# A change to a kernel

A Trainium2 kernel in Tile. Each change is traced through the code before it is run; then its result is given, and at the end why.

## The inputs

From the reference program:

~~~python
D_MODEL = 1024
BATCH = 1
SEQ = 512
DEPTH = 2
N_META = 16
S5_GROUP = 16
S5_GROUPS = D_MODEL // S5_GROUP
S5_STATE = 64
N_HEADS = 16
HEAD_DIM = D_MODEL // N_HEADS
D_FF = ((8 * D_MODEL + 3 * 256 - 1) // (3 * 256)) * 256
Q_BLOCK = 128
N_A_LAYERS = DEPTH // 2
N_B_LAYERS = DEPTH - N_A_LAYERS
RMS_EPS = 1e-6
DT_MIN = 1e-3
DT_MAX = 1e-1
kernel_name = "s5_yoco_stickbreaking_hybrid"
_drawn_inputs = setup_inputs
def setup_inputs(seed: int = 0) -> dict:
    key = jax.random.key(seed)
    ks = jax.random.split(key, 24)
    f32 = jnp.float32
    G, P, C = S5_GROUPS, S5_STATE, S5_GROUP
    HD = N_HEADS * HEAD_DIM
    x = jax.random.normal(ks[0], (BATCH, SEQ, D_MODEL), f32)
    meta_tokens = jax.random.normal(ks[1], (N_META, D_MODEL), f32)
    norm_mix = 1.0 + 0.02 * jax.random.normal(ks[2], (DEPTH, D_MODEL), f32)
    norm_ffn = 1.0 + 0.02 * jax.random.normal(ks[3], (DEPTH, D_MODEL), f32)
    n_idx = jnp.arange(P, dtype=f32)
    s5_a_re = -0.5 + 0.01 * jax.random.normal(ks[4], (N_A_LAYERS, G, P), f32)
    s5_a_im = math.pi * n_idx + 0.01 * jax.random.normal(ks[5], (N_A_LAYERS, G, P), f32)
    s5_log_dt = jax.random.uniform(ks[6], (N_A_LAYERS, G), f32, math.log(DT_MIN), math.log(DT_MAX))
    s5_b_re = jax.random.normal(ks[7], (N_A_LAYERS, G, P, C), f32) * (2 * C) ** -0.5
    s5_b_im = jax.random.normal(ks[8], (N_A_LAYERS, G, P, C), f32) * (2 * C) ** -0.5
    s5_c_re = jax.random.normal(ks[9], (N_A_LAYERS, G, C, P), f32) * P ** -0.5
    s5_c_im = jax.random.normal(ks[10], (N_A_LAYERS, G, C, P), f32) * P ** -0.5
    s5_d = jax.random.normal(ks[11], (N_A_LAYERS, D_MODEL), f32)
    s5_w_glu = jax.random.normal(ks[12], (N_A_LAYERS, D_MODEL, 2 * D_MODEL), f32) * D_MODEL ** -0.5
    norm_kv = 1.0 + 0.02 * jax.random.normal(ks[13], (D_MODEL,), f32)
    w_kv = jax.random.normal(ks[14], (D_MODEL, 2 * HD), f32) * D_MODEL ** -0.5
    w_q = jax.random.normal(ks[15], (N_B_LAYERS, D_MODEL, HD), f32) * D_MODEL ** -0.5
    w_o = jax.random.normal(ks[16], (N_B_LAYERS, HD, D_MODEL), f32) * HD ** -0.5
    w_ffn_in = jax.random.normal(ks[17], (DEPTH, D_MODEL, 2 * D_FF), f32) * D_MODEL ** -0.5
    w_ffn_out = jax.random.normal(ks[18], (DEPTH, D_FF, D_MODEL), f32) * D_FF ** -0.5
    norm_final = 1.0 + 0.02 * jax.random.normal(ks[19], (D_MODEL,), f32)
    return {"x": x, "meta_tokens": meta_tokens, "norm_mix": norm_mix, "norm_ffn": norm_ffn,
            "s5_a_re": s5_a_re, "s5_a_im": s5_a_im, "s5_log_dt": s5_log_dt,
            "s5_b_re": s5_b_re, "s5_b_im": s5_b_im, "s5_c_re": s5_c_re, "s5_c_im": s5_c_im,
            "s5_d": s5_d, "s5_w_glu": s5_w_glu, "norm_kv": norm_kv, "w_kv": w_kv,
            "w_q": w_q, "w_o": w_o, "w_ffn_in": w_ffn_in, "w_ffn_out": w_ffn_out,
            "norm_final": norm_final}
def setup_inputs(seed=0):
    import zlib
    import numpy as np
    out = dict(_drawn_inputs(seed))
    spreads = {}
    factors = {'norm_mix': 5.137,
     'norm_ffn': 2.989,
     's5_a_re': 8.0,
     'norm_kv': 4.878,
     'norm_final': 2.846}
    for name, (base, spread) in spreads.items():
        noise = np.random.default_rng([zlib.crc32(name.encode()), seed]).standard_normal(out[name].shape)
        drawn = base * np.exp(spread * noise) if base else spread * noise
        out[name] = __import__('jax').numpy.asarray(drawn.astype(out[name].dtype))
    for name, factor in factors.items():
        out[name] = (out[name] * factor).astype(out[name].dtype)
    return out
~~~

## The kernel

This version passes the check below. Parts that the changes do not touch are left out, as marked.

~~~python
import math
from contextlib import ExitStack
import numpy as np
import concourse.bass as bass
import concourse.tile as tile
from concourse import mybir
from concourse._compat import with_exitstack
F32 = mybir.dt.float32
F32R = mybir.dt.float32r
BF16 = mybir.dt.bfloat16
I32 = mybir.dt.int32
ACTF = mybir.ActivationFunctionType
ALU = mybir.AluOpType
PSUM = bass.MemoryType.PSUM
DRAM = bass.MemoryType.DRAM
D = 1024
KD = D // 128
NTOK = 528
NREAL = 512
T = 8
NCH = NTOK // T
NG = 64
NPAIR = NG // 2
NST = 64
CH = 16
NH = 16
AHEAD = 2
SQB = 6
PADW = (T - 1) * CH
GLU1 = (2, 2, 2, 3, 3, 3, 4, 4, 5, 5, 5, 6, 7)
FILLS = {3: (3, 3), 4: (5, 4), 5: (4, 4), 6: (5, 5), 7: (2, 3), 8: (2, 4), 9: (2, 5)}
N1F = len(GLU1)
PAIRS = (6, 0, 4, 1, 3, 2, 5, 7)
HD = 64
DFF = 2816
KF = DFF // 128
EPS = 1e-6
MAGIC = 12582912.0
G_MIX0, G_FFN0, G_KV, G_MIX1, G_FFN1, G_FIN, G_D = range(7)
OFF = {0: 0, 1: 128, 2: 256, 3: 384}
@with_exitstack
def trunk_kernel(ctx, tc, xu, xn, prm, octp, gvec, c_id, c_rev, c_i16, c_blk, c_mask,
# ... lines 43 to 45 left out
    base = ctx.enter_context(tc.tile_pool(name="base", bufs=1))
    raw_p = ctx.enter_context(tc.tile_pool(name="wraw", bufs=3))
    wh_p = ctx.enter_context(tc.tile_pool(name="wh", bufs=3))
    wl_p = ctx.enter_context(tc.tile_pool(name="wl", bufs=3))
    rs_p = ctx.enter_context(tc.tile_pool(name="rs", bufs=1))
    x_p = ctx.enter_context(tc.tile_pool(name="xs", bufs=1))
    dram = ctx.enter_context(tc.tile_pool(name="dram", bufs=1, space=DRAM))
    h = [base.tile([128, NTOK], F32, tag=f"h{k}", name=f"h{k}") for k in range(KD)]
    gv = base.tile([128, 7, KD], F32, tag="gv", name="gv")
    ident = base.tile([128, 128], F32, tag="ident", name="ident")
    ones = base.tile([128, 128], F32, tag="ones", name="ones")
    epsc = base.tile([128, 1], F32, tag="epsc", name="epsc")
    steps = []
    def add_w(src, n, kt):
        for f in range(n):
            k0 = 0
            while k0 < kt:
                nk = min(8, kt - k0)
                steps.append((src, f, k0, nk))
                k0 += nk
# ... lines 66 to 80 left out
    def w_load(n):
        while state["load"] <= min(n, len(steps) - 1):
            i = state["load"]
            src, f, k0, nk = steps[i]
            r = raw_p.tile([128, 8, 128], F32, tag="raw", name=f"raw{i}")
            sp.dma_start(out=r[:, 0:nk, :], in_=src[f, :, k0 * 128:(k0 + nk) * 128].rearrange("p (k m) -> p k m", m=128))
            raws[i] = r
            state["load"] += 1
    def w_split(n):
        while state["split"] <= min(n, len(steps) - 1):
# ... lines 91 to 96 left out
            else:
                wh = wh_p.tile([128, 8, 128], F32R, tag="wh", name=f"wh{i}")
                wl = wl_p.tile([128, 8, 128], F32R, tag="wl", name=f"wl{i}")
# ... lines 100 to 103 left out
    def w_next(ahead=AHEAD):
        i = state["use"]
        w_split(i + ahead)
        state["use"] += 1
        return splits.pop(i), steps[i][3], steps[i][2]
    def mm_steps(ps, xh, xl, cols, first=True, last=True, split_at=0, by_bank=False):
        (wh, wl), nk, k0 = w_next(AHEAD if split_at == 0 else AHEAD - 1)
        for k in range(nk):
# ... lines 112 to 121 left out
            yield
    def mm_tile(ps, xh, xl, cols, first=True, last=True):
        for _ in mm_steps([ps[:, 0], ps[:, 1]], xh, xl, cols, first, last):
            pass
    COLS_A = [(0, 0, 264), (1, 264, 264)]
    def x_tiles(n, lo=0, hi=KD, pre="x"):
        a = [x_p.tile([128, n], F32R, tag=f"{pre}h{k}", name=f"xh{k}") for k in range(lo, hi)]
        b = [x_p.tile([128, n], F32R, tag=f"{pre}l{k}", name=f"xl{k}") for k in range(lo, hi)]
        return a, b
    def split_x(k, xh, xl, n, gain):
        if gain is None:
            act.activation(out=xh[k], in_=h[k][:, 0:n], func=ACTF.Copy)
            dve.tensor_tensor(out=xl[k], in0=h[k][:, 0:n], in1=xh[k], op=ALU.subtract)
        else:
            g = gv[:, gain, k:k + 1]
            act.activation(out=xh[k], in_=h[k][:, 0:n], func=ACTF.Copy, scale=g)
            dve.scalar_tensor_tensor(out=xl[k], in0=h[k][:, 0:n], scalar=g, in1=xh[k], op0=ALU.mult, op1=ALU.subtract)
    def ssq_add(k, ssq, n, first):
        e = pool
        if first:
            e.tensor_tensor(out=ssq, in0=h[k][:, 0:n], in1=h[k][:, 0:n], op=ALU.mult)
        else:
            sq = rs_p.tile([128, NTOK], F32, tag="sq", name="sq")
            e.tensor_tensor(out=sq[:, 0:n], in0=h[k][:, 0:n], in1=h[k][:, 0:n], op=ALU.mult)
            e.tensor_tensor(out=ssq, in0=ssq, in1=sq[:, 0:n], op=ALU.add)
    def new_ssq(n):
        t = rs_p.tile([128, NTOK], F32, tag="ssq", name="ssq")
        return t[:, 0:n]
    def make_rstd(ps, ssq, n, tmp, mid=None):
        m = n // 2
        r = rs_p.tile([128, NTOK], F32, tag="rstd", name="rstd")
# ... lines 153 to 172 left out
    with ExitStack() as s5x:
        s5 = s5x.enter_context(tc.tile_pool(name="s5", bufs=1))
        psum = s5x.enter_context(tc.tile_pool(name="psA", bufs=3, space=PSUM))
        pstg = s5x.enter_context(tc.tile_pool(name="psS", bufs=1, space=PSUM))
        def bank2(name):
            return psum.tile([128, 2, 512], F32, tag="b2", name=name)
        def bank1(name):
            return pstg.tile([128, 512], F32, tag=name, name=name)
        ct = s5.tile([128, NPAIR, NCH], F32, tag="ct", name="ct")
        st = s5.tile([128, NPAIR, NCH], F32, tag="st", name="st")
        pr = s5.tile([128, 2, T + 1, NPAIR], F32, tag="pr", name="pr")
        y1 = s5.tile([128, T + 1, NPAIR, 2], F32, tag="y1", name="y1")
        y2 = s5.tile([128, T + 1, NPAIR, 2], F32, tag="y2", name="y2")
        m8 = s5.tile([128, NPAIR], F32, tag="m8", name="m8")
        rsu = s5.tile([128, NCH], F32, tag="rsu", name="rsu")
        dg = s5.tile([128, KD, CH], F32, tag="dg", name="dg")
        i16 = s5.tile([128, CH], F32, tag="i16", name="i16")
        phx = s5.tile([128, NCH, 24], I32, tag="parts", name="phx")
        phc = [s5.tile([128, NCH, 8], I32, tag="part3", name="phc0")] + [phx[:, :, 8 * j:8 * j + 8] for j in range(3)]
        pha = s5.tile([128, NCH, 8], F32, tag="part4", name="pha")
        hpi = s5.tile([128, 1], F32, tag="hpi", name="hpi")
        rev = s5.tile([NCH, NCH], F32, tag="rev", name="rev")
        io1 = s5x.enter_context(tc.tile_pool(name="io1", bufs=1))
        io2 = s5x.enter_context(tc.tile_pool(name="io2", bufs=2))
        io3 = s5x.enter_context(tc.tile_pool(name="io3", bufs=3))
        dect = [io1.tile([128, 4, NCH], F32, tag=f"dec{j}", name=f"dec{j}") for j in range(2)]
        for j in range(2):
            pool.memset(dect[j][:, :, 0:1], 0.0)
        opd, uu, ett_, oo, stg, vps, ysbs, es, es_b = {}, {}, {}, {}, {}, {}, {}, {}, {}
        def loads(o):
            p = io3.tile([128, 704], F32, tag="op", name="op")
            sp.dma_start(out=p, in_=octp[o])
            opd[o], uu[o] = p, h[o].rearrange("p (g c) -> p g c", g=8)
        def pb(o, comp):
            return pr[:, comp, 1:T, 4 * o:4 * o + 4].rearrange("p s a -> p a s").unsqueeze(3).to_broadcast([128, 4, T - 1, CH])
        def sc_stage(o):
            sc_ = bank1("sc")
            act.activation(out=sc_[:, 0:256], in_=opd[o][:, 192:448], func=ACTF.Copy)
            stg[o] = sc_
        def e_stage(o):
            p = opd[o]
            sb_ = bank1("sb")
            b_ = sb_[:, 0:128].rearrange("p (e q c) -> p e q c", e=2, q=4)
            dve.tensor_tensor(out=b_, in0=p[:, 0:128].rearrange("p (e q c) -> p e q c", e=2, q=4),
                              in1=p[:, 128:192].rearrange("p (q c) -> p q c", q=4).unsqueeze(1).to_broadcast([128, 2, 4, CH]), op=ALU.mult)
            et = io1.tile([128, 2, 4, T, CH], F32, tag="e", name="e")
            es[o], es_b[o] = et, b_
            n = T - 1
            def vb(e):
                return b_[:, e].unsqueeze(2).to_broadcast([128, 4, n, CH])
            ta = io1.tile([128, 4, n, CH], F32, tag="ta", name="ta")
            tb = io1.tile([128, 4, n, CH], F32, tag="tb", name="tb")
            dve.tensor_tensor(out=et[:, 0, :, 1:], in0=vb(0), in1=pb(o, 0), op=ALU.mult)
            yield
            dve.tensor_tensor(out=ta, in0=vb(1), in1=pb(o, 1), op=ALU.mult)
            pool.tensor_tensor(out=et[:, 0, :, 1:], in0=et[:, 0, :, 1:], in1=ta, op=ALU.subtract)
            yield
            dve.tensor_tensor(out=et[:, 1, :, 1:], in0=vb(0), in1=pb(o, 1), op=ALU.mult)
            yield
            dve.tensor_tensor(out=tb, in0=vb(1), in1=pb(o, 0), op=ALU.mult)
            pool.tensor_tensor(out=et[:, 1, :, 1:], in0=et[:, 1, :, 1:], in1=tb, op=ALU.add)
            yield
        def e_fin(o):
            b_ = es_b.pop(o)
            act.activation(out=es[o][:, :, :, 0, :], in_=b_, func=ACTF.Copy)
        def e_trans(o):
            et = es.pop(o)
            ep = bank2("ep")
            for e in range(2):
                for q in range(4):
                    pe.transpose(ep[:, e, 128 * q:128 * q + 128], et[:, e, q].rearrange("p s c -> p (s c)"), ident)
            ett = io1.tile([128, 2, 4, 128], F32, tag="et", name="et")
            for e in range(2):
                act.activation(out=ett[:, e], in_=ep[:, e].rearrange("p (q m) -> p q m", q=4), func=ACTF.Copy)
            ett_[o] = ett
        def v_mm(o):
            ett, u = ett_.pop(o), uu[o]
            vp = bank2("vp")
            for e in range(2):
                for g in range(8):
                    q, g2 = divmod(g, 2)
                    pe.matmul(vp[64 * g2:64 * g2 + 64, e, q * NCH:(q + 1) * NCH], lhsT=ett[:, e, q, 64 * g2:64 * g2 + 64],
                              rhs=u[:, g, :], start=True, stop=True)
            vps[o] = vp
        def u_stage(o):
            pool.tensor_tensor(out=uu[o], in0=uu[o], in1=rsu.unsqueeze(1).to_broadcast([128, 8, NCH]), op=ALU.mult)
        def dec_stage(o):
            act.activation(out=dect[o % 2][:, :, 1:], in_=m8[:, 4 * o:4 * o + 4].unsqueeze(2).to_broadcast([128, 4, NCH - 1]), func=ACTF.Copy)
        def drain(g):
            for _ in g:
                pass
        def weave(*gens):
            gens = list(gens)
            while gens:
                gens = [g for g in gens if next(g, 0) is None]
        with tc.tile_pool(name="init", bufs=1) as ini:
            def sm(tag, shape=(128, NPAIR), dt=F32):
                return ini.tile(list(shape), dt, tag=tag, name=tag)
# ... lines 271 to 283 left out
            def square(j):
                sq = ini.tile([128, 8, NCH], F32, tag=f"sq{j}", name="sq")
                act.activation(out=sq, in_=h[j].rearrange("p (g c) -> p g c", g=8), func=ACTF.Square)
                sqs.append(sq)
            def fold(j):
                for b in range(2):
                    pe.matmul(rps[:, b, 0:4 * NCH], lhsT=blk, rhs=sqs[j][:, 4 * b:4 * b + 4, :].rearrange("p g c -> p (g c)"),
                              start=(j == 0), stop=(j == KD - 1))
# ... lines 292 to 329 left out
            def ang_chain():
                dve.tensor_scalar(out=kq, in0=ang, scalar1=0.15915494309189535, scalar2=MAGIC, op0=ALU.mult, op1=ALU.add)
                yield
                dve.tensor_scalar(out=kq, in0=kq, scalar1=MAGIC, scalar2=None, op0=ALU.subtract)
                yield
                for c in (-6.28125, -0.0019350051879882812, -3.0199159819e-07):
                    dve.scalar_tensor_tensor(out=ang, in0=kq, scalar=c, in1=ang, op0=ALU.mult, op1=ALU.add)
                    yield
                dve.tensor_scalar(out=ang, in0=ang, scalar1=4294967296.0 / (2 * math.pi), scalar2=2147483520.0, op0=ALU.mult, op1=ALU.min)
                yield
                dve.tensor_scalar(out=ph[:, 1, :], in0=ang, scalar1=-2147483520.0, scalar2=None, op0=ALU.max)
                yield
# ... lines 342 to 345 left out
            def sincos():
                act.activation(out=sn, in_=ph, func=ACTF.Sin, scale=sc)
                act.activation(out=cs, in_=ph, func=ACTF.Abs)
                act.activation(out=cs, in_=cs, func=ACTF.Sin, scale=-sc, bias=hpi)
            def int_powers(p, cnt):
                w = p.shape[2]
                n = 2
                while n < cnt:
                    m = min(n, cnt - n)
                    pool.tensor_tensor(out=p[:, n, :], in0=p[:, n // 2, :], in1=p[:, n // 2, :], op=ALU.add)
                    if m > 1:
                        pool.tensor_tensor(out=p[:, n + 1:n + m, :], in0=p[:, 1:m, :],
                                           in1=p[:, n:n + 1, :].to_broadcast([128, m - 1, w]), op=ALU.add)
                    n += m
# ... lines 360 to 390 left out
            dec_stage(0)
            def tables(j):
                a = slice(8 * j, 8 * j + 8)
                act.activation(out=pha, in_=phc[j], func=ACTF.Abs)
                act.activation(out=ct[:, a], in_=pha.rearrange("p c a -> p a c"), func=ACTF.Sin, scale=-sc, bias=hpi)
                act.activation(out=st[:, a], in_=phc[j].rearrange("p c a -> p a c"), func=ACTF.Sin, scale=sc)
# ... lines 397 to 417 left out
            def f_chain():
                dve.tensor_scalar(out=am1, in0=pr[:, 0, 1, :], scalar1=1.0, scalar2=None, op0=ALU.subtract)
                a_i = pr[:, 1, 1, :]
                yield
                dve.tensor_tensor(out=fr, in0=am1, in1=are, op=ALU.mult)
                dve.tensor_tensor(out=t0, in0=a_i, in1=aim, op=ALU.mult)
                yield
                dve.tensor_tensor(out=fr, in0=fr, in1=t0, op=ALU.add)
                dve.tensor_tensor(out=fi, in0=a_i, in1=are, op=ALU.mult)
                yield
                dve.tensor_tensor(out=fr, in0=fr, in1=den, op=ALU.mult)
                dve.tensor_tensor(out=t0, in0=am1, in1=aim, op=ALU.mult)
                yield
                dve.tensor_tensor(out=fi, in0=fi, in1=t0, op=ALU.subtract)
                yield
                dve.tensor_tensor(out=fi, in0=fi, in1=den, op=ALU.mult)
                yield
            def fb(x):
                return x.unsqueeze(1).to_broadcast([128, T + 1, NPAIR])
            def q_chain():
                yield from f_chain()
                dve.tensor_tensor(out=qr, in0=pr[:, 0], in1=fb(fr), op=ALU.mult)
                yield
                dve.tensor_tensor(out=qt, in0=pr[:, 1], in1=fb(fi), op=ALU.mult)
                dve.tensor_tensor(out=qi, in0=pr[:, 0], in1=fb(fi), op=ALU.mult)
                yield
                dve.tensor_tensor(out=qr, in0=qr, in1=qt, op=ALU.subtract)
                dve.tensor_tensor(out=qt, in0=pr[:, 1], in1=fb(fr), op=ALU.mult)
                yield
                dve.tensor_tensor(out=qi, in0=qi, in1=qt, op=ALU.add)
            qr, qi, qt = (s5.tile([128, T + 1, NPAIR], F32, tag=("part5", "part6", "part4")[j], name=f"q{j}") for j in range(3))
            sc_stage(0)
            def e_rs():
                yield from e_stage(0)
                pool.tensor_copy(phx[:, 1, :], ph[:, T, 8:NPAIR])
                int_powers(phx, NCH)
                e_fin(0)
                yield from rs_chain()
# ... lines 456 to 460 left out
            for c0, c1 in ((0, 4), (4, NPAIR)):
                if c0:
                    tables(0)
                for g2 in range(2):
                    a = slice(64 * g2, 64 * g2 + 64)
                    act.activation(out=y1[0:64, :, c0:c1, g2], in_=qr[a, :, c0:c1], func=ACTF.Copy)
                    act.activation(out=y1[64:128, :, c0:c1, g2], in_=qi[a, :, c0:c1], func=ACTF.Copy, scale=-1.0)
                    act.activation(out=y2[0:64, :, c0:c1, g2], in_=qi[a, :, c0:c1], func=ACTF.Copy, scale=-1.0)
                    act.activation(out=y2[64:128, :, c0:c1, g2], in_=qr[a, :, c0:c1], func=ACTF.Copy, scale=-1.0)
            pool.tensor_tensor(out=dg, in0=i16.unsqueeze(1).to_broadcast([128, KD, CH]), in1=gv[:, G_D, :].unsqueeze(2).to_broadcast([128, KD, CH]), op=ALU.mult)
        oc = s5x.enter_context(tc.tile_pool(name="oct", bufs=1))
        oc2 = s5x.enter_context(tc.tile_pool(name="oct2", bufs=2))
        oc3 = s5x.enter_context(tc.tile_pool(name="oct3", bufs=3))
        mtile = [oc.tile([128, 8, 128], F32, tag=f"m{i}", name=f"m{i}") for i in range(2)]
        stile = [oc.tile([128, 4, 2, NCH + 1], F32, tag=f"s{i}", name=f"s{i}") for i in range(2)]
        zpad = oc.tile([128, PADW], F32, tag="zpad", name="zpad")
        pool.memset(zpad, 0.0)
        rdt = [dram.tile([CH, 8, PADW + T * CH], F32, tag=f"rd{i}", name=f"rd{i}") for i in range(2)]
        for i in range(2):
            sp.dma_start(out=rdt[i][:, :, 0:PADW].rearrange("c g k -> g c k"), in_=zpad)
            pool.memset(stile[i][:, :, :, 0:1], 0.0)
        zh, zl = x_tiles(NTOK)
        def o_stage(o):
            c_ = stg.pop(o)
            n = T + 1
            def xb(i):
                return c_[:, 128 * i:128 + 128 * i].rearrange("p (g c) -> p g c", g=8).unsqueeze(2).to_broadcast([128, 8, n, CH])
            def yb(y):
                return y[:, :, 4 * o:4 * o + 4, :].rearrange("p s q e -> p (q e) s").unsqueeze(3).to_broadcast([128, 8, n, CH])
            ot = oc3.tile([128, 8, n, CH], F32, tag="ot", name="ot")
            to = oc.tile([128, 8, n, CH], F32, tag="to", name="to")
            dve.tensor_tensor(out=ot, in0=xb(0), in1=yb(y1), op=ALU.mult)
            dve.tensor_tensor(out=to, in0=xb(1), in1=yb(y2), op=ALU.mult)
            pool.tensor_tensor(out=ot, in0=ot, in1=to, op=ALU.add)
            oo[o] = ot
        def r_mm(o):
            ot, p = oo[o], opd.pop(o)
            bb = p[:, 448:704].rearrange("p (g c) -> p g c", g=8)
            rp = bank2("rp")[:, 0]
            for q in range(4):
                for g2 in range(2):
                    pe.matmul(rp[32 * q:32 * q + 32, 0:128], lhsT=bb[:, 2 * q + g2, :],
                              rhs=ot[:, 2 * q + g2, 0:T, :].rearrange("p s c -> p (s c)"), start=(g2 == 0), stop=False)
                pe.matmul(rp[32 * q:32 * q + 32, 0:CH], lhsT=ident[:, 32 * q:32 * q + 32], rhs=dg[:, o, :], start=False, stop=True)
            rsb = oc.tile([128, T * CH], F32, tag="rsb", name="rsb")
            act.activation(out=rsb, in_=rp[:, 0:128], func=ACTF.Copy, scale=gv[:, G_MIX0, o:o + 1])
            return rsb
        def m_dma(o, rsb):
            rd = rdt[o % 2]
            sp.dma_start(out=rd[:, :, PADW:].rearrange("c g k -> g c k"), in_=rsb)
            src = bass.AP(rd.tensor, rd.offset, [[CH, T], [8 * (PADW + T * CH), CH], [PADW + T * CH, 8], [1, T * CH]])
            sp.dma_start(out=mtile[o % 2], in_=src)
        def rot(o):
# ... lines 514 to 518 left out
            def t4(tag):
                return oc.tile([128, 2, 4, NCH], F32, tag=tag, name=tag)
# ... lines 521 to 528 left out
            for e in range(2):
                dve.tensor_tensor_scan(out=w[:, e].rearrange("p a c -> p (a c)"), data0=dec.rearrange("p a c -> p (a c)"),
                                       data1=t1[:, e].rearrange("p a c -> p (a c)"), initial=0.0, op0=ALU.mult, op1=ALU.add)
            yield
            t1, t2 = t4("t1"), t4("t2")
            dve.tensor_tensor(out=t1, in0=w, in1=cb, op=ALU.mult)
            dve.tensor_tensor(out=t2, in0=w, in1=sb, op=ALU.mult)
            yield
            s = stile[o % 2]
            for g2 in range(2):
                a = slice(64 * g2, 64 * g2 + 64)
                dve.tensor_tensor(out=s[0:64, :, g2, 1:], in0=t1[a, 0], in1=t2[a, 1], op=ALU.subtract)
                dve.tensor_tensor(out=s[64:128, :, g2, 1:], in0=t1[a, 1], in1=t2[a, 0], op=ALU.add)
        def y_mm(o):
            u, ot, m, s = uu.pop(o), oo.pop(o), mtile[o % 2], stile[o % 2]
            yp = bank2("yp")
            ysb = oc.tile([NCH, T, 8, CH], F32, tag="ysb", name="ysb")
            for b in range(2):
                for g in range(4 * b, 4 * b + 4):
                    q, g2 = divmod(g, 2)
                    yo = yp[0:NCH, b, 128 * (g % 4):128 * (g % 4) + 128]
                    pe.matmul(yo, lhsT=u[:, g, :], rhs=m[:, g, :], start=True, stop=False)
                    pe.matmul(yo, lhsT=s[:, q, g2, 0:NCH], rhs=ot[:, g, 1:, :].rearrange("p s c -> p (s c)"), start=False, stop=True)
            for b in range(2):
                act.activation(out=ysb.rearrange("p t (b g) c -> p b g t c", b=2)[:, b], in_=yp[0:NCH, b].rearrange("p (g t c) -> p g t c", g=4, t=T), func=ACTF.Copy)
            ysbs[o] = ysb
        def z_out(o):
            ysb = ysbs.pop(o)
            zp = bank2("zp")
            for t in range(T - 1, -1, -1):
                s_ = T - 1 - t
                pe.transpose(zp[:, s_ // 4, (s_ % 4) * NCH:(s_ % 4 + 1) * NCH], ysb[:, t].rearrange("p g c -> p (g c)"), rev)
            zf = oc2.tile([128, NCH, T], F32, tag="zf", name="zf")
            for b in range(2):
                act.activation(out=zf.rearrange("p a s -> p s a")[:, 4 * b:4 * b + 4], in_=zp[:, b, 0:4 * NCH].rearrange("p (s a) -> p s a", s=4), func=ACTF.Gelu_apprx_tanh)
            zff = zf.rearrange("p a s -> p (a s)")
            act.activation(out=zh[o], in_=zff, func=ACTF.Copy)
            zfs[o] = zff
        def z_low(o):
            dve.tensor_tensor(out=zl[o], in0=zfs.pop(o), in1=zh[o], op=ALU.subtract)
        part, big = [], []
        zfs = {}
        def glu1():
            prev = None
            def evac():
                j = len(part)
                if j in (0, 2):
                    t = rs_p.tile([128, 2, 264], F32, tag=("sq", "rstd")[j // 2], name="part")
                elif j < 6:
                    t = x_p.tile([128, 2, 264], F32, tag={1: "sh0", 3: "sl0", 4: "sh1", 5: "sl1"}[j], name="part")
                elif j < 9:
                    if j == 6:
                        big.append(s5.tile([128, 3, 2, 264], F32, tag="parts", name="parts"))
                    t = big[0][:, j - 6]
                else:
                    t = s5.tile([128, 2, 264], F32, tag=f"part{j - 6}", name="part")
# ... lines 585 to 597 left out
        def fill(n):
            for _ in range(n):
                next(g1, None)
# ... lines 601 to 655 left out
        for j_, f in enumerate(PAIRS):
            sg = oc.tile([128, 2, 264], F32, tag=("t1", "t2", "w")[f % 3], name="sg")
# ... lines 658 to 691 left out
    def ffn(xh, xl, n, cols, ssq, gain_out, ssq_out, xo, extra=None, tail=None):
        m = n // 2
        with ExitStack() as fx:
            hp_ = fx.enter_context(tc.tile_pool(name="hid", bufs=1))
            ft = fx.enter_context(tc.tile_pool(name="ft", bufs=2))
            psum = [fx.enter_context(tc.tile_pool(name=f"psF{j}", bufs=2, space=PSUM)) for j in range(2)]
            def bank2(name, j):
                return psum[j].tile([128, 2, 512], F32, tag="b2", name=name)
            hh = [hp_.tile([128, n], F32R, tag=f"hh{k}", name=f"hh{k}") for k in range(KF)]
            hl = [hp_.tile([128, n], F32R, tag=f"hl{k}", name=f"hl{k}") for k in range(KF)]
            rstd = None
            for f in range(KF):
# ... lines 704 to 724 left out
                if rstd is None:
                    rp = bank2("rp", 1)
                    rstd = make_rstd([rp[:, 0], rp[:, 1]], ssq, n, [ft.tile([128, n], F32, tag=x, name=x) for x in ("g", "s")])
                rv = shp(rstd[:, 0:n])
                g_ = ft.tile([128, n], F32, tag="g", name="g")
                s_ = ft.tile([128, n], F32, tag="s", name="s")
# ... lines 731 to 761 left out
    with ExitStack() as ax:
        ac = ax.enter_context(tc.tile_pool(name="ac", bufs=1))
        qk = ax.enter_context(tc.tile_pool(name="qk", bufs=2))
        pj = ax.enter_context(tc.tile_pool(name="pj", bufs=3, space=PSUM))
        pz = ax.enter_context(tc.tile_pool(name="pz", bufs=2, space=PSUM))
        pw = ax.enter_context(tc.tile_pool(name="pw", bufs=2, space=PSUM))
        pp = ax.enter_context(tc.tile_pool(name="pp", bufs=1, space=PSUM))
        def bank(pool_, tag):
            return pool_.tile([128, 512], F32, tag=tag, name=tag)
        keep = ac.tile([128, 128], F32, tag="keep", name="keep")
        hide = rs_p.tile([128, NTOK], F32, tag="sq", name="hide")
# ... lines 773 to 775 left out
        qlz = [[ac.tile([128, NREAL], F32R, tag=f"qlz{e}{j}", name="qlz") for e in range(2)] for j in range(2)]
        vm = [ac.tile([128, 2, 128], F32R, tag=f"vm{j}", name="vm") for j in range(2)]
        wm = ac.tile([128, 512], F32R, tag="wm", name="wm")
# ... lines 779 to 783 left out
        for j in range(1, 4):
            th, tl = (ac.tile([128, 2, NREAL], F32R, tag=f"{t}{j}", name=f"{t}{j}") for t in ("xqh", "xql"))
            xqh += [th[:, k] for k in range(2)]
            xql += [tl[:, k] for k in range(2)]
        of = [ac.tile([128, NREAL], F32, tag=f"of{k}", name=f"of{k}") for k in range(KD)]
# ... lines 789 to 791 left out
        def scaled(ps, src_ps):
            dve.tensor_tensor(out=ps[:, 0:264], in0=src_ps[0][:, 0:264], in1=rb[0][:, 0:264], op=ALU.mult)
            dve.tensor_tensor(out=ps[:, 264:528], in0=src_ps[1][:, 0:264], in1=rb[0][:, 264:528], op=ALU.mult)
        def hold(it):
            next(it)
            for _ in it:
                yield
        def split_q(lo, hi):
            for k in range(lo, hi):
                split_x(k, xqh, xql, NREAL, G_MIX1)
        def proj_k(hp):
            ps = [bank(pj, "pj"), bank(pj, "pj")]
            it = hold(mm_steps(ps, kvh, kvl, COLS_A, split_at=5, by_bank=hp > 0))
            if not rb:
# ... lines 806 to 810 left out
                rb.append(make_rstd(rp, ssq2, NTOK, [ac.tile([128, NTOK], F32, tag=x, name=x) for x in ("kf", "ob")], lambda: split_q(6, KD)))
                act.preload_act_table_set("sigmoid_and_others")
            yield from it
            kf = ac.tile([128, NTOK], F32, tag="kf", name="kf")
            scaled(kf, ps)
            def piece(hh_):
                t = qk.tile([128, NTOK], F32R, tag=f"k{hh_}", name=f"k{hh_}")
                a, b = 64 * hh_, 64 - 64 * hh_
                act.activation(out=t[a:a + 64], in_=kf[a:a + 64], func=ACTF.Copy)
                dve.tensor_tensor(out=t[b:b + 64], in0=kf[a:a + 64], in1=t[a:a + 64], op=ALU.subtract)
                khl[2 * hp + hh_] = t
# ... lines 822 to 824 left out
        def proj_q(hp):
            ps = bank(pj, "pj")
            yield from hold(mm_steps([ps], xqh, xql, [(0, 0, NREAL)], split_at=1))
            qf = ac.tile([128, NTOK], F32, tag="kf", name="qf")[:, 0:NREAL]
            dve.scalar_tensor_tensor(out=qf, in0=ps, scalar=0.125, in1=rb[0][:, 0:NREAL], op0=ALU.mult, op1=ALU.mult)
            def piece(hh_):
                th = qk.tile([128, NREAL], F32R, tag=f"qh{hh_}", name=f"qh{hh_}")
                a, b = 64 * hh_, 64 - 64 * hh_
                act.activation(out=th[a:a + 64], in_=qf[a:a + 64], func=ACTF.Copy)
                act.activation(out=th[b:b + 64], in_=qf[a:a + 64], func=ACTF.Copy)
                tl = qlz[hp % 2][hh_]
                dve.tensor_tensor(out=tl[a:a + 64], in0=qf[a:a + 64], in1=th[a:a + 64], op=ALU.subtract)
                qhh[2 * hp + hh_], ql[2 * hp + hh_] = th, tl
# ... lines 838 to 840 left out
        def proj_v(hp):
# ... lines 842 to 850 left out
            vf = ac.tile([128, NTOK], F32, tag="kf" if hp else "ob", name="vf")
            scaled(vf, ps)
            def piece():
# ... lines 854 to 857 left out
                t = qk.tile([128, 4, 2, 128], F32R, tag="v", name="vhl")
# ... lines 859 to 871 left out
        BLOCKS = {0: [(0, 0, 0, 512, True)], 1: [(0, 1, 128, 400, True), (400, 0, 512, 16, False)],
                  2: [(0, 3, 384, 144, True), (144, 2, 256, 272, True)]}
        UN = (512, 416, 416)
        def att_z(hd, i):
# ... lines 876 to 882 left out
            be = qk.tile([128, n], F32, tag=f"be{i}", name=f"be{i}")
            ga = ac.tile([128, n], F32, tag=f"ga{i}", name=f"ga{i}")
            act.activation(out=ga, in_=z[:, 0:n], func=ACTF.Sigmoid, scale=-1.0)
            act.activation(out=be, in_=z[:, 0:n], func=ACTF.Sigmoid)
            def scan(c0, c1, init):
                m0 = 128 if c0 == 400 else 0
                dve.tensor_tensor_scan(out=ga[:, c0:c1], data0=ga[:, c0:c1], data1=hide[:, m0:m0 + c1 - c0], initial=init, op0=ALU.mult, op1=ALU.max)
# ... lines 890 to 907 left out
        def att_t(hd, gi):
            ca, cb, cc_ = (units[hd, i] for i in range(3))
            def src(kt, b):
                n = 128 if kt < 4 else 16
                if b == 0:
                    return ca[:, 128 * kt:128 * kt + n] if kt < 4 else cb[:, 400:416]
                if b == 1:
                    return cb[:, 128 * (kt - 1):128 * (kt - 1) + n]
                if b == 2:
                    return cc_[:, 144 + 128 * (kt - 2):144 + 128 * (kt - 2) + n]
                return cc_[:, 128 * (kt - 3):128 * (kt - 3) + n]
# ... lines 919 to 934 left out
            th = ac.tile([128, off], F32R, tag=f"wh{gi}", name="wth")
            tl = ac.tile([128, off], F32R, tag=f"wl{gi}", name="wtl")
# ... lines 937 to 939 left out
        def att_pv(hd):
            hp, hh_ = divmod(hd, 2)
            ps = bank(pp, "pv")
            t, m = vhl[hp]
            seq = [(kt, i) for kt in (3, 2, 1, 0, 4) for i in range(1 if kt == 4 else 2)]
            for j, (kt, i) in enumerate(seq):
                gi, off, n = wts[hd, kt]
                pe.matmul(ps[:, 0:n], lhsT=m[:, hh_, :] if kt == 4 else t[:, kt, hh_, :], rhs=wts[hd, "t", gi][i][:, off:off + n],
                          start=(j == 0), stop=(j == len(seq) - 1))
            ob = ac.tile([128, NTOK], F32, tag="ob", name="ob")[0:64, 0:NREAL]
            act.activation(out=ob, in_=ps[64:128], func=ACTF.Copy)
            dve.tensor_tensor(out=of[hp][64 * hh_:64 * hh_ + 64], in0=ps[0:64], in1=ob, op=ALU.add)
        def micro(w):
            ev = {}
            def put(hd, zs, ts, pv):
                for i, s_ in enumerate(zs):
                    ev.setdefault(s_, []).append(lambda i=i: att_z(hd, i))
                for g, s_ in enumerate(ts):
                    ev.setdefault(s_, []).append(lambda g=g: att_t(hd, g))
                if pv is not None:
                    ev.setdefault(pv, []).append(lambda: att_pv(hd))
# ... lines 961 to 973 left out
        def osplit(k):
            oh[k] = x_p.tile([128, NREAL], F32R, tag=f"xh{k}", name=f"oh{k}")
            ol[k] = x_p.tile([128, NREAL], F32R, tag=f"xl{k}", name=f"ol{k}")
            act.activation(out=oh[k], in_=of[k], func=ACTF.Copy)
            dve.tensor_tensor(out=ol[k], in0=of[k], in1=oh[k], op=ALU.subtract)
        def o_mm(wd, ps, k):
            wh, wl = wd[0]
            for j, (w, x) in enumerate(((wh, oh), (wh, ol), (wl, oh))):
                pe.matmul(ps, lhsT=w[:, k, :], rhs=x[k], start=(k == 0 and j == 0), stop=(k == KD - 1 and j == 2))
        def o_pre():
            def spare(j):
                return lambda: [ac.tile([128, 8, 128], F32R, tag=f"{t}{j}", name=t) for t in ("xqh", "xql")]
# ... lines 986 to 1001 left out
        def all_steps():
            for hp in range(KD):
                yield from proj_k(hp)
                if hp == 0:
                    yield from proj_v(hp)
                yield from proj_q(hp)
                if hp:
                    yield from proj_v(hp)
            yield from o_pre()
# ... lines 1011 to 1048 left out
    HN = NREAL // 2
    def tail(bank2, hh, hl):
        d = KD - 1
        fo = [x_p.tile([128, NREAL], F32, tag=f"xh{k}", name=f"fo{k}") for k in range(KD)]
# ... lines 1053 to 1055 left out
        sq7 = x_p.tile([128, NREAL], F32, tag="xl0", name="sq7")
        sml = x_p.tile([128, 16], F32, tag="xl2", name="sml")
        def cs(c):
            return slice(c * HN, c * HN + HN)
        def half(c, hooks):
            ps = banks[c][:, 0, 0:HN]
            for i, ((wh, wl), k, kk) in enumerate(seq):
                for fn in hooks.get(i, ()):
                    fn()
                for j, (w, x) in enumerate(((wh, hh), (wh, hl), (wl, hh))):
                    pe.matmul(ps, lhsT=w[:, k, :], rhs=x[kk][:, cs(c)], start=(i == 0 and j == 0), stop=(i == KF - 1 and j == 2))
        def add_sq(c):
            dve.tensor_tensor(out=h[d][:, cs(c)], in0=h[d][:, cs(c)], in1=banks[c][:, 0, 0:HN], op=ALU.add)
            act.activation(out=sq7[:, cs(c)], in_=h[d][:, cs(c)], func=ACTF.Square)
        def sums(c):
            rp = bank2("rp", c)
            for j in range(2):
                for q, t in enumerate((ssq4, sq7)):
                    pe.matmul(rp[:, 0, j:j + 1], lhsT=t[:, c * HN + 128 * j:c * HN + 128 * j + 128], rhs=ones[:, 0:1], start=(q == 0), stop=(q == 1))
            return rp
        def chain(c, rp):
            vv, tt, rr = (sml[:, 6 * c + 2 * j:6 * c + 2 * j + 2] for j in range(3))
            dve.tensor_scalar(out=vv, in0=rp[:, 0, 0:2], scalar1=1.0 / D, scalar2=EPS, op0=ALU.mult, op1=ALU.add)
            dve.tensor_scalar(out=tt.bitcast(I32), in0=vv.bitcast(I32), scalar1=1, scalar2=None, op0=ALU.logical_shift_right)
            dve.tensor_scalar(out=rr.bitcast(I32), in0=tt.bitcast(I32), scalar1=-1.0, scalar2=float(0x5F3759DF), op0=ALU.mult, op1=ALU.add)
            for _ in range(3):
                dve.tensor_tensor(out=tt, in0=rr, in1=rr, op=ALU.mult)
                dve.scalar_tensor_tensor(out=tt, in0=tt, scalar=-0.5, in1=vv, op0=ALU.mult, op1=ALU.mult)
                dve.scalar_tensor_tensor(out=rr, in0=tt, scalar=1.5, in1=rr, op0=ALU.add, op1=ALU.mult)
            return rr
        def spread(c, rr, rp):
            rb = rp[:, 1, 0:HN]
            for j in range(2):
                pe.matmul(rb[:, 128 * j:128 * j + 128], lhsT=rr[:, j:j + 1].to_broadcast([128, 128]), rhs=ident, start=True, stop=True)
            return rb
        def scale(c, k, r):
            dve.scalar_tensor_tensor(out=fo[k][:, cs(c)], in0=h[k][:, cs(c)], scalar=gv[:, G_FIN, k:k + 1], in1=r, op0=ALU.mult, op1=ALU.mult)
            q = sp if k % 2 else act
            q.dma_start(out=out[k][:, cs(c)], in_=fo[k][:, cs(c)])
        box = {}
        def h1():
            box["rp"] = sums(0)
            box["rr"] = chain(0, box["rp"])
        def h2():
            box["rb"] = spread(0, box["rr"], box["rp"])
# ... lines 1101 to 1114 left out
def _build(tc, *args):
    with tc.manual_schedule():
        trunk_kernel(tc, *args)
def _pack(i):
# ... lines 1119 to 1124 left out
    o["xn"] = c(tok[::-1].T.reshape(KD, 128, NTOK).transpose(1, 0, 2))
    def gp(m):
        m = m.reshape((NPAIR, 2, NST) + m.shape[2:])
        return m.transpose((1, 2, 0) + tuple(range(3, m.ndim))).reshape((128, NPAIR) + m.shape[3:])
    ldt = np.broadcast_to(a["s5_log_dt"][0][:, None], (NG, NST))
    o["prm"] = c(np.stack([gp(a["s5_a_re"][0]), gp(a["s5_a_im"][0]), gp(ldt)], 1))
    br, bi = a["s5_b_re"][0], a["s5_b_im"][0]
    cr, ci = a["s5_c_re"][0].transpose(0, 2, 1), a["s5_c_im"][0].transpose(0, 2, 1)
    g0 = np.broadcast_to(a["norm_mix"][0].reshape(NG, 1, CH), (NG, NST, CH))
    bw = np.stack([gp(br), gp(bi)], 1)
    gu = gp(g0)
    def dup(x, y):
        return np.concatenate([x.transpose(1, 0, 2), y.transpose(1, 0, 2)], 0)
    c1, c2, b2 = dup(cr, cr), dup(ci, ci), dup(br, bi)
    bb = np.zeros((128, NG, 2, CH), f)
    bb[:, 0::2, 0], bb[:, 1::2, 1] = b2[:, 0::2], b2[:, 1::2]
    o["octp"] = c(np.stack([np.concatenate([
        bw[:, :, 4 * k:4 * k + 4].reshape(128, 128), gu[:, 4 * k:4 * k + 4].reshape(128, 64),
        c1[:, 8 * k:8 * k + 8].reshape(128, 128), c2[:, 8 * k:8 * k + 8].reshape(128, 128),
        bb[:, 8 * k:8 * k + 8].reshape(128, 256)], 1) for k in range(KD)]))
    vecs = [a["norm_mix"][0], a["norm_ffn"][0], a["norm_kv"], a["norm_mix"][1], a["norm_ffn"][1], a["norm_final"], a["s5_d"][0]]
    o["gvec"] = c(np.stack([v.reshape(KD, 128).T for v in vecs], 1))
    o["c_id"] = np.eye(128, dtype=f)
    o["c_rev"] = c(np.eye(NCH, dtype=f)[::-1])
    o["c_i16"] = c(np.tile(np.eye(CH, dtype=f), (8, 1)))
    o["c_blk"] = c(np.kron(np.eye(T, dtype=f), np.ones((CH, CH), f)))
    q, k = np.meshgrid(np.arange(128), np.arange(128), indexing="ij")
    o["c_mask"] = c(np.stack([k > q, k <= q])).astype(f)
    def pw(w, order=None):
        kt, n = w.shape[0] // 128, w.shape[1] // 128
        p = w.reshape(kt, 128, n, 128).transpose(2, 1, 0, 3).reshape(n, 128, kt * 128)
        return c(p if order is None else p[order])
    def inter(n):
        return [j for f_ in range(n) for j in (f_, f_ + n)]
# ... lines 1159 to 1167 left out
_ORDER = ["xu", "xn", "prm", "octp", "gvec", "c_id", "c_rev", "c_i16", "c_blk", "c_mask",
          "w_glu", "w_in0", "w_out0", "w_kv", "w_q", "w_o", "w_in1", "w_out1"]
def kernel(**inputs):
# ... lines 1171 to 1177 left out
    for name in _ORDER:
        arrays[f"in_{name}"] = packed[name]
        args.append(nc.dram_tensor(f"in_{name}", packed[name].shape, _mybir.dt.float32, kind="ExternalInput").ap())
    args.append(nc.dram_tensor("out_0", (KD, 128, NREAL), _mybir.dt.float32, kind="ExternalOutput").ap())
# ... lines 1182 to 1187 left out
~~~

## The check

Each version is built for the chip and then run in the instruction-level simulator with its race detector on. The run must end, and the outputs must be finite and agree with the reference within bounds. A version can fail by a data race, a semaphore race, a deadlock, NaN or inf, wrong values, a read of memory that it has not written, or a refusal by the build. The simulator fills memory that was never written with NaN and refuses most reads of bytes that still belong to an earlier tile. Tile gives a tile its slot at its first write; tiles of one tag take their slots in the order in which the code first writes them, while other ready work may be reordered; a deadlock over slots is found when the kernel is built. The race detector takes semaphore waits and drains, with what follows from them, as order. Queue order serves between TensorE's matmuls and transposes, except in the row-tile case below; on another engine it does not order a compute instruction's write after an earlier compute instruction's read, whatever the distance. It also counts as data races, when nothing orders them, two engines on one PSUM bank and 32-partition quadrant, reads included; two matmuls from different row tiles of one tiling mode into one bank and quadrant; and two Pool instructions in which different Q7 cores both read or both write the same 16 partitions, the cores being counted from each operand's start partition. A wait on an engine's compute instruction covers its earlier compute instructions. Most reads of SBUF or PSUM bytes last written under another tensor's name are refused, padding included.

## Change 1, to the kernel above

~~~diff
--- before.py
+++ after.py
@@ -181,8 +181,7 @@
         ct = s5.tile([128, NPAIR, NCH], F32, tag="ct", name="ct")
         st = s5.tile([128, NPAIR, NCH], F32, tag="st", name="st")
         pr = s5.tile([128, 2, T + 1, NPAIR], F32, tag="pr", name="pr")
-        y1 = s5.tile([128, T + 1, NPAIR, 2], F32, tag="y1", name="y1")
-        y2 = s5.tile([128, T + 1, NPAIR, 2], F32, tag="y2", name="y2")
+        q3 = s5.tile([128, T + 1, KD, 3, 4], F32, tag="q3", name="q3")
         m8 = s5.tile([128, NPAIR], F32, tag="m8", name="m8")
         rsu = s5.tile([128, NCH], F32, tag="rsu", name="rsu")
         dg = s5.tile([128, KD, CH], F32, tag="dg", name="dg")
@@ -200,14 +199,15 @@
             pool.memset(dect[j][:, :, 0:1], 0.0)
         opd, uu, ett_, oo, stg, vps, ysbs, es, es_b = {}, {}, {}, {}, {}, {}, {}, {}, {}
         def loads(o):
-            p = io3.tile([128, 704], F32, tag="op", name="op")
+            p = io3.tile([128, 576], F32, tag="op", name="op")
             sp.dma_start(out=p, in_=octp[o])
             opd[o], uu[o] = p, h[o].rearrange("p (g c) -> p g c", g=8)
         def pb(o, comp):
             return pr[:, comp, 1:T, 4 * o:4 * o + 4].rearrange("p s a -> p a s").unsqueeze(3).to_broadcast([128, 4, T - 1, CH])
         def sc_stage(o):
             sc_ = bank1("sc")
-            act.activation(out=sc_[:, 0:256], in_=opd[o][:, 192:448], func=ACTF.Copy)
+            act.activation(out=sc_[:, 0:256].rearrange("p (i e x) -> p i e x", i=2, e=2),
+                           in_=opd[o][:, 192:320].rearrange("p (i x) -> p i x", i=2).unsqueeze(2).to_broadcast([128, 2, 2, 64]), func=ACTF.Copy)
             stg[o] = sc_
         def e_stage(o):
             p = opd[o]
@@ -434,6 +434,10 @@
                 yield
             def fb(x):
                 return x.unsqueeze(1).to_broadcast([128, T + 1, NPAIR])
+            def q4(t):
+                return t.rearrange("p s (o q) -> p s o q", q=4)
+            def qv(k):
+                return q3[:, :, :, k, :]
             def q_chain():
                 yield from f_chain()
                 dve.tensor_tensor(out=qr, in0=pr[:, 0], in1=fb(fr), op=ALU.mult)
@@ -441,10 +445,11 @@
                 dve.tensor_tensor(out=qt, in0=pr[:, 1], in1=fb(fi), op=ALU.mult)
                 dve.tensor_tensor(out=qi, in0=pr[:, 0], in1=fb(fi), op=ALU.mult)
                 yield
-                dve.tensor_tensor(out=qr, in0=qr, in1=qt, op=ALU.subtract)
+                dve.tensor_tensor(out=qv(0), in0=q4(qr), in1=q4(qt), op=ALU.subtract)
+                act.activation(out=qv(2), in_=qv(0), func=ACTF.Copy, scale=-1.0)
                 dve.tensor_tensor(out=qt, in0=pr[:, 1], in1=fb(fr), op=ALU.mult)
                 yield
-                dve.tensor_tensor(out=qi, in0=qi, in1=qt, op=ALU.add)
+                dve.scalar_tensor_tensor(out=qv(1), in0=q4(qi), scalar=-1.0, in1=q4(qt), op0=ALU.mult, op1=ALU.subtract)
             qr, qi, qt = (s5.tile([128, T + 1, NPAIR], F32, tag=("part5", "part6", "part4")[j], name=f"q{j}") for j in range(3))
             sc_stage(0)
             def e_rs():
@@ -458,21 +463,13 @@
             u_stage(0)
             v_mm(0)
             drain(e_stage(1))
-            for c0, c1 in ((0, 4), (4, NPAIR)):
-                if c0:
-                    tables(0)
-                for g2 in range(2):
-                    a = slice(64 * g2, 64 * g2 + 64)
-                    act.activation(out=y1[0:64, :, c0:c1, g2], in_=qr[a, :, c0:c1], func=ACTF.Copy)
-                    act.activation(out=y1[64:128, :, c0:c1, g2], in_=qi[a, :, c0:c1], func=ACTF.Copy, scale=-1.0)
-                    act.activation(out=y2[0:64, :, c0:c1, g2], in_=qi[a, :, c0:c1], func=ACTF.Copy, scale=-1.0)
-                    act.activation(out=y2[64:128, :, c0:c1, g2], in_=qr[a, :, c0:c1], func=ACTF.Copy, scale=-1.0)
+            tables(0)
             pool.tensor_tensor(out=dg, in0=i16.unsqueeze(1).to_broadcast([128, KD, CH]), in1=gv[:, G_D, :].unsqueeze(2).to_broadcast([128, KD, CH]), op=ALU.mult)
         oc = s5x.enter_context(tc.tile_pool(name="oct", bufs=1))
         oc2 = s5x.enter_context(tc.tile_pool(name="oct2", bufs=2))
         oc3 = s5x.enter_context(tc.tile_pool(name="oct3", bufs=3))
         mtile = [oc.tile([128, 8, 128], F32, tag=f"m{i}", name=f"m{i}") for i in range(2)]
-        stile = [oc.tile([128, 4, 2, NCH + 1], F32, tag=f"s{i}", name=f"s{i}") for i in range(2)]
+        stile = [oc.tile([128, 2, 4, NCH + 1], F32, tag=f"s{i}", name=f"s{i}") for i in range(2)]
         zpad = oc.tile([128, PADW], F32, tag="zpad", name="zpad")
         pool.memset(zpad, 0.0)
         rdt = [dram.tile([CH, 8, PADW + T * CH], F32, tag=f"rd{i}", name=f"rd{i}") for i in range(2)]
@@ -485,22 +482,22 @@
             n = T + 1
             def xb(i):
                 return c_[:, 128 * i:128 + 128 * i].rearrange("p (g c) -> p g c", g=8).unsqueeze(2).to_broadcast([128, 8, n, CH])
-            def yb(y):
-                return y[:, :, 4 * o:4 * o + 4, :].rearrange("p s q e -> p (q e) s").unsqueeze(3).to_broadcast([128, 8, n, CH])
+            def yb(k):
+                return q3[:, :, o, k:k + 2, :].rearrange("p s k q -> p (k q) s").unsqueeze(3).to_broadcast([128, 8, n, CH])
             ot = oc3.tile([128, 8, n, CH], F32, tag="ot", name="ot")
             to = oc.tile([128, 8, n, CH], F32, tag="to", name="to")
-            dve.tensor_tensor(out=ot, in0=xb(0), in1=yb(y1), op=ALU.mult)
-            dve.tensor_tensor(out=to, in0=xb(1), in1=yb(y2), op=ALU.mult)
+            dve.tensor_tensor(out=ot, in0=xb(0), in1=yb(0), op=ALU.mult)
+            dve.tensor_tensor(out=to, in0=xb(1), in1=yb(1), op=ALU.mult)
             pool.tensor_tensor(out=ot, in0=ot, in1=to, op=ALU.add)
             oo[o] = ot
         def r_mm(o):
             ot, p = oo[o], opd.pop(o)
-            bb = p[:, 448:704].rearrange("p (g c) -> p g c", g=8)
+            bb = p[:, 320:576].rearrange("p (r c) -> p r c", r=8)
             rp = bank2("rp")[:, 0]
             for q in range(4):
-                for g2 in range(2):
-                    pe.matmul(rp[32 * q:32 * q + 32, 0:128], lhsT=bb[:, 2 * q + g2, :],
-                              rhs=ot[:, 2 * q + g2, 0:T, :].rearrange("p s c -> p (s c)"), start=(g2 == 0), stop=False)
+                for e in range(2):
+                    pe.matmul(rp[32 * q:32 * q + 32, 0:128], lhsT=bb[:, 2 * q + e, :],
+                              rhs=ot[:, 4 * e + q, 0:T, :].rearrange("p s c -> p (s c)"), start=(e == 0), stop=False)
                 pe.matmul(rp[32 * q:32 * q + 32, 0:CH], lhsT=ident[:, 32 * q:32 * q + 32], rhs=dg[:, o, :], start=False, stop=True)
             rsb = oc.tile([128, T * CH], F32, tag="rsb", name="rsb")
             act.activation(out=rsb, in_=rp[:, 0:128], func=ACTF.Copy, scale=gv[:, G_MIX0, o:o + 1])
@@ -535,20 +532,22 @@
             dve.tensor_tensor(out=t2, in0=w, in1=sb, op=ALU.mult)
             yield
             s = stile[o % 2]
-            for g2 in range(2):
-                a = slice(64 * g2, 64 * g2 + 64)
-                dve.tensor_tensor(out=s[0:64, :, g2, 1:], in0=t1[a, 0], in1=t2[a, 1], op=ALU.subtract)
-                dve.tensor_tensor(out=s[64:128, :, g2, 1:], in0=t1[a, 1], in1=t2[a, 0], op=ALU.add)
+            dve.tensor_tensor(out=s[:, 0, :, 1:], in0=t1[:, 0], in1=t2[:, 1], op=ALU.subtract)
+            dve.tensor_tensor(out=s[:, 1, :, 1:], in0=t1[:, 1], in1=t2[:, 0], op=ALU.add)
         def y_mm(o):
             u, ot, m, s = uu.pop(o), oo.pop(o), mtile[o % 2], stile[o % 2]
             yp = bank2("yp")
             ysb = oc.tile([NCH, T, 8, CH], F32, tag="ysb", name="ysb")
-            for b in range(2):
-                for g in range(4 * b, 4 * b + 4):
-                    q, g2 = divmod(g, 2)
-                    yo = yp[0:NCH, b, 128 * (g % 4):128 * (g % 4) + 128]
-                    pe.matmul(yo, lhsT=u[:, g, :], rhs=m[:, g, :], start=True, stop=False)
-                    pe.matmul(yo, lhsT=s[:, q, g2, 0:NCH], rhs=ot[:, g, 1:, :].rearrange("p s c -> p (s c)"), start=False, stop=True)
+            def yo(g):
+                return yp[0:NCH, g // 4, 128 * (g % 4):128 * (g % 4) + 128]
+            for g in range(8):
+                pe.matmul(yo(g), lhsT=u[:, g, :], rhs=m[:, g, :], start=(g % 4 == 0), stop=False)
+            for q in range(4):
+                for e in range(2):
+                    for g2 in range(2):
+                        a = slice(64 * g2, 64 * g2 + 64)
+                        pe.matmul(yo(2 * q + g2), lhsT=s[a, e, q, 0:NCH], rhs=ot[a, 4 * e + q, 1:, :].rearrange("p s c -> p (s c)"),
+                                  start=False, stop=(e == 1))
             for b in range(2):
                 act.activation(out=ysb.rearrange("p t (b g) c -> p b g t c", b=2)[:, b], in_=yp[0:NCH, b].rearrange("p (g t c) -> p g t c", g=4, t=T), func=ACTF.Copy)
             ysbs[o] = ysb
@@ -1133,15 +1132,14 @@
     g0 = np.broadcast_to(a["norm_mix"][0].reshape(NG, 1, CH), (NG, NST, CH))
     bw = np.stack([gp(br), gp(bi)], 1)
     gu = gp(g0)
-    def dup(x, y):
-        return np.concatenate([x.transpose(1, 0, 2), y.transpose(1, 0, 2)], 0)
-    c1, c2, b2 = dup(cr, cr), dup(ci, ci), dup(br, bi)
-    bb = np.zeros((128, NG, 2, CH), f)
-    bb[:, 0::2, 0], bb[:, 1::2, 1] = b2[:, 0::2], b2[:, 1::2]
+    cw = np.stack([gp(cr), gp(ci)], 1)
+    bb = np.zeros((128, NPAIR, 2, 2, CH), f)
+    for g2 in range(2):
+        for e in range(2):
+            bb[64 * g2:64 * g2 + 64, :, e, g2] = bw[64 * g2:64 * g2 + 64, e]
     o["octp"] = c(np.stack([np.concatenate([
         bw[:, :, 4 * k:4 * k + 4].reshape(128, 128), gu[:, 4 * k:4 * k + 4].reshape(128, 64),
-        c1[:, 8 * k:8 * k + 8].reshape(128, 128), c2[:, 8 * k:8 * k + 8].reshape(128, 128),
-        bb[:, 8 * k:8 * k + 8].reshape(128, 256)], 1) for k in range(KD)]))
+        cw[:, :, 4 * k:4 * k + 4].reshape(128, 128), bb[:, 4 * k:4 * k + 4].reshape(128, 256)], 1) for k in range(KD)]))
     vecs = [a["norm_mix"][0], a["norm_ffn"][0], a["norm_kv"], a["norm_mix"][1], a["norm_ffn"][1], a["norm_final"], a["s5_d"][0]]
     o["gvec"] = c(np.stack([v.reshape(KD, 128).T for v in vecs], 1))
     o["c_id"] = np.eye(128, dtype=f)
~~~

### Trace

1. The hunks, in order.
- `y1`, `y2` are replaced by `q3` [128, 9, 8, 3, 4] in pool `s5`.
- `loads`: tag `op` shrinks from 704 to 576 columns.
- `sc_stage`: ScalarE fills PSUM `sc_[:, 0:256]` from columns 192:320 with a broadcast over `e`.
- New views `q4`, `qv`.
- `q_chain`: VectorE writes `qv(0)` and `qv(1)`, ScalarE writes `qv(2)`.
- The sixteen ScalarE copies into `y1`/`y2` go; `tables(0)` stays.
- `stile` becomes [128, 2, 4, 67].
- `o_stage`: `yb(k)` reads `q3`.
- `r_mm`: `bb` is columns 320:576; `rhs` is slot `4 * e + q` of `ot`.
- `rot`: two writes of `s` over 128 partitions replace four.
- `y_mm`: eight `u` matmuls first, then sixteen matmuls with 64 contraction rows, into banks 0 and 1 of `yp`.
- `_pack`: `cw` and a new `bb`.

2. Packing. The widths are 128 + 64 + 128 + 256 = 576, equal to the tile. `cw` lies at 192:320 as (re/im, q, c), on partitions 64·g2 + state. `bb` lies at 320:576 as (q, e, g2, c), so `r = 2q + e` and each row has 32 columns. Both slices match their readers.

3. `sc_stage`. The output is (i, e, x) = (2, 2, 64) fp32, a legal four-byte PSUM write by ScalarE. The input is (i, broadcast 2, 64). Then `xb(i)` views 128 columns as 8 slots of 16, and slot 4e + q holds C_i of pair q for both e. All 256 columns are written before `o_stage` reads them.

4. `q3`. Are all bytes written? `qv(k)` is [128, 9, 8, 4] and `q4` gives (s, o, q) = (9, 8, 4) from 32 pairs. The values are `qv(0)` = Qr, `qv(1)` = −(qi + qt) = −Qi, `qv(2)` = −Qr, so k = 0, 1, 2 are all covered. The ScalarE copy reads what VectorE wrote in the same tile, a read-after-write dependency that Tile tracks. `q3` takes 864 floats per partition against 2 × 576 before, so space falls. The removed copies were readers of `qt`'s neighbours `qr` and `qi`; tag `part4` is shared by `pha` and `qt`, and its reuse by `tables(0)` waits on the tile release, not on those copies. Lines 456 to 460 are partly left out.

5. `o_stage`. `q3[:, :, o, k:k + 2, :]` merges (k q): k steps 4 floats and q steps 1, so the merge is contiguous with 8 entries. For e = 0, `ot` = Cr·Qr − Ci·Qi, the real part. For e = 1, `ot` = −Cr·Qi − Ci·Qr, minus the imaginary part. These are the old halves, now on the free axis.

6. `r_mm`. For q = 0: `lhsT=bb[:, 0, :]` with `rhs=ot[:, 0]` and `start=True`, then `bb[:, 1, :]` with `ot[:, 4]`, into `rp[0:32]`. For q = 3: rows 6 and 7 with slots 3 and 7, into `rp[96:128]`. Column (g2, c) of `bb` is nonzero only on partitions of g2, so each group sums Br·Re − Bi·Im over its own states. Every matmul uses all 128 rows, and each q owns a quadrant, so no start flag clears another group. Closed.

7. `rot`. `s[:, 0, :, 1:]` is [128, 4, 66], as are `t1[:, 0]` and `t2[:, 1]`. Both inputs start at partition 0. The printed `pool.memset(stile[i][:, :, :, 0:1], 0.0)` fits the new shape and writes column 0.

8. `y_mm`, the flags. Do the groups overwrite one another? g = 0 has `start=True` and clears the bits of bank 0 on partitions 0 to 95, since NCH = 66 touches three quadrants. g = 1, 2, 3 find their columns clear and overwrite. g = 4 does the same for bank 1. The Trainium skill, "PSUM — Partial Sum Buffer", names this idiom as working: the start flag on the first matmul in the bank only, with disjoint columns. The later matmuls add where bits are set. The sum is right if the writes are ordered.

9. `y_mm`, the second loop, by hand.
- q = 0, e = 0, g2 = 0: `lhsT=s[0:64, 0, 0, 0:66]`, `rhs=ot[0:64, 0, 1:]`, output `yp[0:66, 0, 0:128]`.
- q = 0, e = 0, g2 = 1: `s[64:128, 0, 0]`, `ot[64:128, 0]`, output `yp[0:66, 0, 128:256]`.
- q = 0, e = 1: the same two outputs, slot 4, `stop=True`.
- q = 1: columns 256:384 and 384:512 of bank 0.
- q = 2: `yo(4)`, `yo(5)` in bank 1, columns 0:128 and 128:256.
- q = 3, last: `yo(6)`, `yo(7)` in bank 1.
Each operand pair starts at the same partition, 0 or 64, with 64 rows. The Trainium skill, "TensorE: Matmul & The Clock Gate", states that the row position of a tile follows the start partition of `lhsT` and `rhs`, and that matmuls in different row groups run concurrently. So g2 = 0 and g2 = 1 are two row tiles of one 64-row tiling mode, issued back to back.

10. Do the two row tiles share a bank and quadrant? `yo(2 * q + g2)` has bank `g // 4`, the same for 2q and 2q + 1, and both write partitions 0 to 65. They share quadrants 0, 1 and 2 of one bank and differ only in columns. The PSUM page warns that a different address in the same bank and quadrant still collides, and that software has to synchronise different row tiles.

11. What orders them? No wait, drain or other instruction is written between the two `pe.matmul` calls. Both are TensorE writes into the single tile `yp`, and Tile gives two TensorE instructions queue order only. The check does not accept queue order across row tiles and counts exactly this pair as a data race. The g2 = 0 and g2 = 1 matmuls read the same tiles `s` and `ot`, so no dependency wait on TensorE arises between them. The old loop used `s[:, q, g2, 0:NCH]` over all 128 rows, one row tile throughout, and `v_mm` splits by output partition with full rows; the conflict is new.

12. Remaining places. The ScalarE copies out of `yp` each follow the matmuls of their own bank through the tile dependency, and the layout (b, g, t, c) is unchanged. Every column of both banks is written on partitions 0 to 65.

13. Weighing. Packing, shapes, signs and flags close. The one fault is in `y_mm`: `yo(0)` from rows 0:64 and `yo(1)` from rows 64:128 write bank 0 of `yp` on the same quadrants with nothing between them, on every schedule, at the first call. A lesser possibility is that the build objects to the tile shape of 64 rows by 66 columns, which no printed line indicates. The forecast is a data race on PSUM in the first `y_mm`.

Verdict before the run: it fails with a data race (chance of passing: 7 in 100).

### Result

The version failed with a data race.

~~~text
PsumBankConflict: PSUM bank conflict (core 0): PE WRITE(yp_547) and the earlier PE WRITE(yp_547) both use PSUM bank 4, partitions 0-31, and nothing orders them: the earlier instruction is PE instruction #97 and engine PE is only synchronized with PE instructions through #60. PSUM collision: two Tensor Engine matmuls from different row tiles (stationary operands at SBUF partitions 0 and 64, tiling mode 64x128) write the same PSUM bank quadrant (partitions 0-65 and 0-65) without ordering. The PE array runs different row tiles of one tiling mode concurrently; on trn2 this is NRT error 1004 (PSUM_COLLISION) at 4 or more fp32 columns per matmul and silently wrong sums at 1-2 columns.
Prior Instruction I-557 :  PE Matmult out=[dt.float32@yp_547_set:[[1024, 66], [1, 128]]] in=[dt.float32@ot_423_set+16:[[1152, 64], [1, 128]], dt.float32@s0_396_set:[[536, 64], [1, 66]]] start_tensor_calc=False stop_tensor_calc=False tile_size=(64, 128) tile_position=(0, 0) 
Current Instruction I-558 :  PE Matmult out=[dt.float32@yp_547_set+128:[[1024, 66], [1, 128]]] in=[dt.float32@ot_423_set+73744:[[1152, 64], [1, 128]], dt.float32@s0_396_set+34304:[[536, 64], [1, 66]]] start_tensor_calc=False stop_tensor_calc=False tile_size=(64, 128) tile_position=(64, 0) 
~~~

## Trying a fix

Step 11 found it: I-557 (`s[0:64]`, `yo(0)`) and I-558 (`s[64:128]`, `yo(1)`, offset 128) write `yp_547` in bank 4 from tile positions (0, 0) and (64, 0) unordered. The repair gives each `g2` its own bank, with start flags and evacuation to match.

~~~diff
--- before.py
+++ after.py
@@ -540,7 +540,7 @@
             ysb = oc.tile([NCH, T, 8, CH], F32, tag="ysb", name="ysb")
             def yo(g):
-                return yp[0:NCH, g // 4, 128 * (g % 4):128 * (g % 4) + 128]
+                return yp[0:NCH, g % 2, 128 * (g // 2):128 * (g // 2) + 128]
             for g in range(8):
-                pe.matmul(yo(g), lhsT=u[:, g, :], rhs=m[:, g, :], start=(g % 4 == 0), stop=False)
+                pe.matmul(yo(g), lhsT=u[:, g, :], rhs=m[:, g, :], start=(g < 2), stop=False)
             for q in range(4):
                 for e in range(2):
@@ -550,5 +550,5 @@
                                   start=False, stop=(e == 1))
             for b in range(2):
-                act.activation(out=ysb.rearrange("p t (b g) c -> p b g t c", b=2)[:, b], in_=yp[0:NCH, b].rearrange("p (g t c) -> p g t c", g=4, t=T), func=ACTF.Copy)
+                act.activation(out=ysb.rearrange("p t (g b) c -> p b g t c", b=2)[:, b], in_=yp[0:NCH, b].rearrange("p (g t c) -> p g t c", g=4, t=T), func=ACTF.Copy)
             ysbs[o] = ysb
         def z_out(o):
~~~

Among the 64-row matmuls, row tile 0 now writes only bank 0 of `yp`, row tile 64 only bank 1; g = 0 and g = 1 are the first matmuls in those banks and clear the bits. Four groups of 128 columns fill each bank, and the copy puts slot q of bank g2 at group 2q + g2. No space is added. The risk left is a wrong value or race that the first message hid; the recounted signs and layouts make it small. Chance of passing: 88 in 100.

The patched version stopped with an error in the simulator.

~~~text
RuntimeError: I-561: start=False matmul into yp_547 outside an open accumulation group in that PSUM bank (none started, already stopped, or the data belongs to another group): missing start=True?
~~~

### A second try, on top of the first

The row-tile race is gone; a second fault of the change now shows. The first message makes I-557 and I-558 the q = 0, e = 0 pair. Counted on, I-559 and I-560 are q = 0, e = 1, both with `stop=(e == 1)` true, and I-561 is q = 1, e = 0, g2 = 0, writing columns 128:256 of bank 0 with `start=False`. Only one matmul per bank has `start=True`, so its four column ranges form one group, and I-559 closed that group. Restarting at q = 1 would drop the `u` product already there. The repair keeps each bank's group open to its last matmul, q = 3, e = 1. `r_mm` does likewise: its one stop, on columns 0:CH, ends the whole 128-column group.

~~~diff
--- before.py
+++ after.py
@@ -548,5 +548,5 @@
                         a = slice(64 * g2, 64 * g2 + 64)
                         pe.matmul(yo(2 * q + g2), lhsT=s[a, e, q, 0:NCH], rhs=ot[a, 4 * e + q, 1:, :].rearrange("p s c -> p (s c)"),
-                                  start=False, stop=(e == 1))
+                                  start=False, stop=(q == 3 and e == 1))
             for b in range(2):
                 act.activation(out=ysb.rearrange("p t (g b) c -> p b g t c", b=2)[:, b], in_=yp[0:NCH, b].rearrange("p (g t c) -> p g t c", g=4, t=T), func=ACTF.Copy)
~~~

Each bank now has one start, at g = 0 or g = 1, and one stop, at q = 3, e = 1, so all twelve matmuls between or at those ends lie in one open group. The first three stops per bank were the only early ones. The `u` matmuls for g = 2 to 7 already passed with `start=False` in other columns, which supports a group per bank. Wrong values further on remain the main risk. Chance of passing: 89 in 100.

The patched version passed the check.

The run confirms the one open group per bank and the copy order on the check's inputs; nothing was run on a chip. The patch cures the race by separate banks, adds no wait and keeps the change. The banks of the first try remove the collision; the second try alters only the stop flags, which answers the simulator's refusal and by itself mends nothing that a chip would get wrong. "Its one stop" of `r_mm` is one per `q`, four in all.

## Why change 1 failed

Two rules decide it. The Trainium skill, "PSUM — Partial Sum Buffer", says that different row tiles cannot access one bank at once and that software must order them. The old loop was safe because `s[:, q, g2, 0:NCH]` took all 128 rows, a single row tile.

The second rule is the simulator's: for these matmuls, which all write partitions 0 to 65, one with `start=False` needs an open group in its bank, and a stop closes that group for all its columns. The old loop set `start=True` for every `g`, so each `g` opened a group before its own stop.

On a chip the two differ. That page reports error 1004 for colliding row tiles from 4 columns up, and these matmuls write 128 (this kernel not run on a chip). It also says that setting `last_mm` has no observable effect, so the early stop as such would not change the sums there.

The trace in hindsight. Steps 9 to 11 decided the first fault and hold. Step 8 weighed the start flags and the written bits, which serve the sums, but did not follow `stop=(e == 1)`; so step 13 was wrong to count the flags as closed and to speak of one fault. The first try kept the same stop and met the second fault. Step 4 rested in part on left-out lines for the order of `qt` and `pha` under tag `part4`. The doubt of step 13 about the build refusing a 64-row tile is settled: the kernel was built, with `tile_size=(64, 128)`. The patched version alters only `y_mm`, and its pass supports the packing, signs and layouts of steps 2 to 7 in the simulator.

To carry over. When a change slices matmul operands to start at different SBUF partitions, work out the PSUM bank and quadrants of each row tile's output. Disjoint columns in one bank and quadrant do not separate different row tiles of one tiling mode; they need different banks, different quadrants of the bank, or a wait or drain between them. When several sums share one start flag in a bank, also follow the stop flags, which the simulator checks: only the last matmul of that shared group may close it.
